# A change to a kernel

A Trainium2 kernel in raw Bass. Each change is traced through the code before it is run; then its result is given, and at the end why.

## The inputs

From the reference program:

~~~python
D_MODEL = 1024
BATCH = 1
SEQ = 256
DEPTH = 1
HEAD_DIM = 64
NSA_HEADS = 8
NSA_GROUPS = 2
NSA_HPG = NSA_HEADS // NSA_GROUPS
CMP_LEN = 32
CMP_STRIDE = 16
CMP_HIDDEN = 256
SEL_BLOCK = 64
SEL_TOPN = 16
WINDOW = 512
SB_HEADS = 8
Q_BLOCK = 128
ROPE_THETA = 10000.0
PEER_HEADS = 8
PEER_NKEYS = 128
PEER_N_EXPERTS = PEER_NKEYS * PEER_NKEYS
PEER_QDIM = 256
PEER_TOPK = 16
PEER_CHUNK = 128
EPS = 1e-6
NEG = -1e30
NSA_W = NSA_HEADS * HEAD_DIM
KV_W = NSA_GROUPS * HEAD_DIM
SB_W = SB_HEADS * HEAD_DIM
IN_WIDTH = NSA_W + 6 * KV_W + 3 * NSA_HEADS + 3 * SB_W + 2 * D_MODEL
kernel_name = "hybrid_nsa_stickbreaking_peer_block"
_drawn_inputs = setup_inputs
def setup_inputs(seed: int = 0) -> dict:
    key = jax.random.key(seed)
    ks = jax.random.split(key, 20)
    f = jnp.float32
    nrm = lambda k, shape, sc: jax.random.normal(k, shape, f) * sc
    L = DEPTH
    return {
        "x": nrm(ks[0], (BATCH, SEQ, D_MODEL), 1.0),
        "norm1_g": 1.0 + nrm(ks[1], (L, D_MODEL), 0.02),
        "w_in": nrm(ks[2], (L, D_MODEL, IN_WIDTH), D_MODEL ** -0.5),
        "q_norm_g": 1.0 + nrm(ks[3], (L, HEAD_DIM), 0.02),
        "k_norm_g": 1.0 + nrm(ks[4], (L, 3, HEAD_DIM), 0.02),
        "cmp_pos_k": nrm(ks[5], (L, CMP_LEN, HEAD_DIM), 0.1),
        "cmp_pos_v": nrm(ks[6], (L, CMP_LEN, HEAD_DIM), 0.1),
        "cmp_k_w1": nrm(ks[7], (L, CMP_LEN * HEAD_DIM, CMP_HIDDEN), (CMP_LEN * HEAD_DIM) ** -0.5),
        "cmp_k_w2": nrm(ks[8], (L, CMP_HIDDEN, HEAD_DIM), CMP_HIDDEN ** -0.5),
        "cmp_v_w1": nrm(ks[9], (L, CMP_LEN * HEAD_DIM, CMP_HIDDEN), (CMP_LEN * HEAD_DIM) ** -0.5),
        "cmp_v_w2": nrm(ks[10], (L, CMP_HIDDEN, HEAD_DIM), CMP_HIDDEN ** -0.5),
        "w_branch_nsa": nrm(ks[11], (L, NSA_W, D_MODEL), NSA_W ** -0.5),
        "w_branch_sb": nrm(ks[12], (L, SB_W, D_MODEL), SB_W ** -0.5),
        "w_out": nrm(ks[13], (L, D_MODEL, D_MODEL), D_MODEL ** -0.5),
        "norm2_g": 1.0 + nrm(ks[14], (L, D_MODEL), 0.02),
        "peer_w_query": nrm(ks[15], (L, D_MODEL, PEER_HEADS * PEER_QDIM), D_MODEL ** -0.5),
        "peer_subkeys": nrm(ks[16], (L, 2, PEER_NKEYS, PEER_QDIM // 2), (PEER_QDIM // 2) ** -0.5),
        "peer_u": nrm(ks[17], (L, PEER_N_EXPERTS, D_MODEL), D_MODEL ** -0.5),
        "peer_v": nrm(ks[18], (L, PEER_N_EXPERTS, D_MODEL), 0.5),
    }
def setup_inputs(seed=0):
    import zlib
    import numpy as np
    out = dict(_drawn_inputs(seed))
    spreads = {}
    factors = {'q_norm_g': 4.612, 'k_norm_g': 5.526, 'cmp_pos_k': 2.995}
    for name, (base, spread) in spreads.items():
        noise = np.random.default_rng([zlib.crc32(name.encode()), seed]).standard_normal(out[name].shape)
        drawn = base * np.exp(spread * noise) if base else spread * noise
        out[name] = __import__('jax').numpy.asarray(drawn.astype(out[name].dtype))
    for name, factor in factors.items():
        out[name] = (out[name] * factor).astype(out[name].dtype)
    return out
~~~

## The kernel

This version passes the check below. Parts that the changes do not touch are left out, as marked.

~~~python
from contextlib import ExitStack
import numpy as np
import concourse.bass as bass
from concourse import mybir
F32 = mybir.dt.float32
F32R = mybir.dt.float32r
U32 = mybir.dt.uint32
ALU = mybir.AluOpType
ACT = mybir.ActivationFunctionType
AXX = mybir.AxisListType.X
P = 128
D = 1024
T = 256
TB = T // P
# ... lines 15 to 60 left out
def build(nc, x_d, wpre_d, u_d, v_d, par_d, cst_d, kep_d, out_d):
    with ExitStack() as ctx:
# ... lines 63 to 66 left out
        bank = [ctx.enter_context(nc.psum_tensor(f"bank{i}", [P, 512], F32)) for i in range(8)]
# ... lines 68 to 97 left out
        out_parts_v = ((0, 0, 512), (0, 512, 512), (1, 0, 512), (1, 512, 512))
# ... lines 99 to 106 left out
        h = carve(TB * D).rearrange("p (b d) -> p b d", b=TB)
# ... lines 108 to 119 left out
        xs = carve(TB * D).rearrange("p (b d) -> p b d", b=TB)
# ... lines 121 to 186 left out
        tile_used = sem("tile_used")
        dve_step = sem("dve_step")
        act_step = sem("act_step")
        N = {}
        def S(name):
            if name not in N:
                N[name] = sem(name)
            return N[name]
        def is_split(n):
            return n not in T_W1
        def splits(n):
            return n - sum(w < n for w in T_W1)
        def slot(n):
            return splits(n) % SPLIT
        def slot_user(n):
            m = n - 1
            while not is_split(m) or splits(m) > splits(n) - SPLIT:
                m -= 1
            return m
        def branch_tile(i):
            return T_BR + max(2 * i - 1, 0)
        def out_tile(i):
            return T_BR + min(2 * i + 2, 15)
        def mix_splits(i):
            first = branch_tile(i) + SPLIT
            return range(first, first + (1 if i == 0 else 3 if i == 7 else 2))
        def each_tile(eng, count, body):
            steps = count // UNROLL
            if steps > 1:
                with eng.Fori(0, steps) as i:
                    for j in range(UNROLL):
                        body(i, j)
                for j in range(count - steps * UNROLL):
                    body(steps, j)
            else:
                for j in range(count):
                    body(0, j)
        block = ctx.enter_context(nc.Block())
        @block.sync
        def _(sp):
            for f in range(2):
                c = slice(f * 512, (f + 1) * 512)
                sp.dma_start(h[:, 0, c], x_d[0:P, c]).then_inc(x0_in[f], 16)
            for f in range(2):
                c = slice(f * 512, (f + 1) * 512)
                sp.dma_start(h[:, 1, c], x_d[P:2 * P, c]).then_inc(x1_in[f], 16)
            def load(slot, src):
                sp.dma_start(raw[:, slot, :], src).then_inc(loaded[slot], 16)
            load(0, wpre_d[0])
            load(1, wpre_d[1])
            sp.dma_start(par, par_d).then_inc(par_in, 16)
            load(2, wpre_d[2])
            sp.dma_start(cst, cst_d).then_inc(cst_in, 16)
            load(3, wpre_d[3])
            w1_between = {5: (0, 1), 10: (2,), 11: (3,), 12: (4, 5), 13: (6, 7)}
            for n in range(RING, T_QSB + RING):
                if is_split(n):
                    sp.wait_ge(lo_done, splits(n) - RING + 1)
                    load(splits(n) % RING, wpre_d[n])
                for z in w1_between.get(n, ()):
                    sp.dma_start(w1[:, z, :], wpre_d[T_W1[z]]).then_inc(w1_in[z], 16)
            def stream(src, first, at_, count):
                def one(i, j):
                    sp.wait_ge(lo_done, i * UNROLL + splits(first + at_ + j - RING + 1))
                    load(splits(first + at_ + j) % RING,
                         src[bass.ds(i * UNROLL + (at_ + j), 1)].rearrange("a p c -> (a p) c"))
                each_tile(sp, count, one)
            begin = T_QSB + RING
            stream(wpre_d, 0, begin, T_WQ + 8 - begin)
            sp.wait_ge(S("h_sum"), 2 * TB)
            for b in range(TB):
                sp.dma_start(out_d[b * P:(b + 1) * P, :], h[:, b, :]).then_inc(S("h_saved"), 16)
            stream(wpre_d, 0, T_WQ + 8, N_PRE - T_WQ - 8)
            stream(u_d, N_PRE, 0, NBLK)
            stream(v_d, N_PRE + NBLK, 0, HALF)
            sp.wait_ge(S("h_saved"), 16 * TB)
            sp.wait_ge(tile_used, N_PRE + NBLK + T // 32)
# ... lines 264 to 273 stand in the diff
                pe.wait_ge(hi_done, splits(n + 1))
                pe.wait_ge(lo_done, splits(n + 1))
            def tposed(n, out):
                need(n)
                s = slot(n)
                for k in range(KT):
                    xh, xl = (xhi[:, k, :], xlo[:, k, :]) if n < T_WQ else (xqh[k], xql[k])
                    wh, wl = hi[:, s, k * P:(k + 1) * P], lo[:, s, k * P:(k + 1) * P]
                    pe.matmul(out, wh, xh, start=(k == 0), stop=False)
                    pe.matmul(out, wh, xl, start=False, stop=False)
                    m = pe.matmul(out, wl, xh, start=False, stop=(k == KT - 1))
                m.then_inc(tile_used, 1)
            def two_tiles_x_high_first(n, out, low_out, m, out_m, low_out_m, x_ready, both_m=None):
                need(n)
                xx = [(xhi[:, k, :], xlo[:, k, :]) if n < T_WQ else (xqh[k], xql[k]) for k in range(KT)]
                s, sm = slot(n), slot(m)
                own_low = low_out is not out
                def x_low(k):
                    pe.wait_ge(S("xlo_ready"), x_ready + k + 1)
                    return pe.matmul(low_out, hi[:, s, k * P:(k + 1) * P], xx[k][1], start=own_low and k == 0,
                                     stop=(k == KT - 1), skip_group_check=True)
                for k, (xh, _) in enumerate(xx):
                    pe.wait_ge(S("xhi_ready"), x_ready + k + 1)
                    pe.matmul(out, hi[:, s, k * P:(k + 1) * P], xh, start=(k == 0), stop=False, skip_group_check=True)
                    pe.matmul(out, lo[:, s, k * P:(k + 1) * P], xh, start=False, stop=own_low and k == KT - 1,
                              skip_group_check=True)
                for k in range(4):
                    x_low(k)
                pe.wait_ge(hi_done, splits(m + 1))
                if own_low:
                    pe.matmul(both_m, hi[:, sm, 0:P], xq[0], start=True, stop=False, skip_group_check=True)
                for k, (xh, _) in enumerate(xx):
                    if k or not own_low:
                        pe.matmul(out_m, hi[:, sm, k * P:(k + 1) * P], xh, start=(k == 0), stop=False,
                                  skip_group_check=True)
                for k in range(4, KT):
                    done = x_low(k)
                done.then_inc(tile_used, 1)
                for k, (_, xl) in enumerate(xx):
                    if k or not own_low:
                        pe.matmul(low_out_m, hi[:, sm, k * P:(k + 1) * P], xl, start=False,
                                  stop=own_low and k == KT - 1, skip_group_check=True)
                pe.wait_ge(lo_done, splits(m + 1))
                for k, (xh, _) in enumerate(xx):
                    done = pe.matmul(out_m, lo[:, sm, k * P:(k + 1) * P], xh, start=False, stop=(k == KT - 1),
                                     skip_group_check=True)
                done.then_inc(tile_used, 1)
            def tposed_low_last(n, out):
                s = slot(n)
                pe.wait_ge(hi_done, splits(n + 1))
                xx = [(xhi[:, k, :], xlo[:, k, :]) if n < T_WQ else (xqh[k], xql[k]) for k in range(KT)]
                for k, (xh, xl) in enumerate(xx):
                    wh = hi[:, s, k * P:(k + 1) * P]
                    pe.matmul(out, wh, xh, start=(k == 0), stop=False)
                    pe.matmul(out, wh, xl, start=False, stop=False)
                pe.wait_ge(lo_done, splits(n + 1))
                for k, (xh, _) in enumerate(xx):
                    m = pe.matmul(out, lo[:, s, k * P:(k + 1) * P], xh, start=False, stop=(k == KT - 1))
                m.then_inc(tile_used, 1)
            def query_tile(n, out):
                need(n)
                s = slot(n)
                for k in range(KT):
                    wh, wl = hi[:, s, k * P:(k + 1) * P], lo[:, s, k * P:(k + 1) * P]
                    if k < len(xq):
                        pe.matmul(out, wh, xq[k], start=(k == 0), stop=False, skip_group_check=True)
                    else:
                        pe.matmul(out[:, 0:T], wh, xqh[k], start=False, stop=False, skip_group_check=True)
                        pe.matmul(out[:, T:2 * T], wh, xql[k], start=False, stop=True, skip_group_check=True)
                    m = pe.matmul(out[:, 0:T], wl, xqh[k], start=False, stop=(k == KT - 1), skip_group_check=True)
                m.then_inc(tile_used, 1)
            def normal(n, i, outs):
                need(n)
                s = slot(n)
                for b in range(TB):
                    for kk in range(2):
                        k = 2 * i + kk
# ... lines 351 to 364 left out
            def transpose_h():
                for k in range(KT):
                    if k % 4 == 0:
                        pe.wait_ge(S("h_sum"), TB * (k // 4 + 1))
                    for b in range(TB):
# ... lines 370 to 373 left out
            def rstd_rows():
                pe.wait_ge(S("xs_ready"), 3)
                for b in range(TB):
# ... lines 377 to 406 left out
            def gate_logits_T():
                pe.wait_ge(S("gn_exp"), 1)
                pe.wait_ge(S("tok"), 2)
                for b in range(TB):
# ... lines 411 to 454 left out
            for s in range(4):
                for b in range(TB):
# ... lines 457 to 460 left out
            for a in range(4):
                for b in range(TB):
# ... lines 463 to 474 left out
            rows = (slice(0, HD), slice(HD, P))
            def scores(p, br):
# ... lines 477 to 484 left out
                for c0, q_, w_ in ((0, slice(0, P), P), (P, slice(P, T), T)):
                    for i, r in enumerate(rows):
                        m = pe.matmul(bank[4 + i][:, c0:c0 + w_], qT[r, p, q_], kT[r, 2 * br + g, 0:w_],
                                      start=True, stop=True)
                if br == 0:
                    for b in range(TB):
                        for i, r in enumerate(rows):
# ... lines 492 to 494 left out
            def sticks(p):
# ... lines 496 to 499 left out
                for i, r in enumerate(rows):
                    pe.matmul(z_bank[i][:, 0:T], ksbT[r, p, 0:P], qsbT[r, p, :], start=True, stop=True)
                for i, r in enumerate(rows):
# ... lines 503 to 510 left out
            def probs_T(p, i):
# ... lines 512 to 524 left out
                for b in range(TB):
# ... lines 526 to 536 left out
            def by_values(p):
# ... lines 538 to 540 left out
                for br in range(2):
                    vcol = slice((2 * br + g) * HD, (2 * br + g + 1) * HD)
                    p0 = 384 * br
                    for i, r in enumerate(rows):
                        pe.matmul(bank[3][r, 0:T], vsw[:, 0, vcol], pT[i][:, p0:p0 + T], start=(br == 0), stop=False)
                    for i, r in enumerate(rows):
                        pe.matmul(bank[3][r, P:T], vsw[:, 1, vcol], pT[i][:, p0 + T:p0 + 384], start=False, stop=False)
                for i, r in enumerate(rows):
# ... lines 549 to 552 left out
                for i, r in enumerate(rows):
                    vcol = slice((2 * p + i) * HD, (2 * p + i + 1) * HD)
                    pe.matmul(bank[3][r, T:2 * T], vsb[:, 0, vcol], stick_a[:, i, 0:T], start=True, stop=False)
                for i, r in enumerate(rows):
                    vcol = slice((2 * p + i) * HD, (2 * p + i + 1) * HD)
# ... lines 558 to 604 left out
            for i in range(8):
# ... lines 606 to 614 left out
                for b in range(TB):
                    mh, ml = mixh[:, i % 2, b * P:(b + 1) * P], mixl[:, i % 2, b * P:(b + 1) * P]
                    three.append(((mh, hi), (mh, lo), (ml, hi)))
                if i < 7:
                    for b in range(TB):
                        for st_, (a_, w_) in enumerate(three[b]):
# ... lines 621 to 623 left out
                else:
                    for f in range(2):
                        for b in range(TB):
                            for st_, (a_, w_) in enumerate(three[b]):
# ... lines 628 to 632 left out
            def key_scores(j):
# ... lines 634 to 636 left out
                for p_ in range(2):
                    for b in range(TB):
# ... lines 639 to 713 left out
            for w, src in enumerate((i1f, i2f)):
                for b in range(TB):
# ... lines 716 to 718 left out
            for b in range(TB):
# ... lines 720 to 728 left out
            def v_tile(i, j, base, first=False, parts=None):
# ... lines 730 to 734 left out
                for b in range(TB):
# ... lines 736 to 740 left out
                    for st_, (a_, w_) in enumerate(three):
# ... lines 742 to 745 left out
            def last_two():
                for b, c, w in out_parts_v:
                    for j in (NBLK - 2, NBLK - 1):
# ... lines 749 to 755 left out
                        for st_, (a_, w_) in enumerate(((wh, hi), (wh, lo), (wl, hi))):
                            m = pe.matmul(bank[2 * b + c // 512][:, c % 512:c % 512 + w], a_, w_[:, s, c:c + w],
                                          start=False, stop=(j == NBLK - 1 and st_ == 2), skip_group_check=True)
                    m.then_inc(S("sum_ready"), 1)
# ... lines 760 to 768 left out
        def _(act):
# ... lines 770 to 795 left out
            for f in range(2):
                c = slice(f * 512, (f + 1) * 512)
# ... lines 798 to 800 left out
            for b in range(TB):
# ... lines 802 to 805 left out
                else:
                    for f in range(2):
                        c = slice(f * 512, (f + 1) * 512)
# ... lines 809 to 825 left out
            for b in range(TB):
                m = act.activation(nrm_a[:, b * T:(b + 1) * T], bank[6 + b][:, 0:T], ACT.Square)
            m.then_inc(S("sqk"), 1)
            for b in range(TB):
# ... lines 830 to 844 left out
            for b in range(TB):
# ... lines 846 to 906 left out
            def exps(p, i):
                act.wait_ge(S("negmax"), p + 1)
                for c, (c0, w_) in enumerate(((0, P), (P, T), (414, P), (414 + P, T), (384, NC_), (384 + NC_, NC_))):
# ... lines 910 to 972 left out
            for b in range(TB):
                act.wait_ge(S("h_sum"), TB + b + 1)
# ... lines 975 to 1046 left out
                if j % 2:
                    act.wait_ge(S("u_sum"), i * UNROLL + (base + j - 1 - LAG + 2 - WIDE_0))
                low_copy(i, j, base)
                if j % 2:
                    gelu_sums(i, j - 1, base)
            def u_step(i, j, base=0):
                loop_hi(i, N_PRE + base + j + SPLIT)
                gelu_pair(i, j, base)
            def u_step_g(i, j):
                squares_b(i, j, 2)
                loop_hi(i, N_PRE + HALF + j + SPLIT)
                relu_b(i, j, 2)
                gelu_pair(i, j, HALF)
            act.preload_act_table_set(GELU)
            act.wait_ge(S("h_saved"), 16 * TB)
            each_tile(act, WIDE_0, u_step)
            for t in range(WIDE_0, WIDE_0 + LAG):
                loop_hi(0, N_PRE + t + SPLIT)
                low_copy(0, t, 0)
            each_tile(act, WIDE_1 - WIDE_0 - LAG, u_step_wide)
            for t in range(WIDE_1, WIDE_1 + 2):
                loop_hi(0, N_PRE + t + SPLIT)
                act.wait_ge(S("u_sum"), 2 * (t - WIDE_1) + WIDE_1 - LAG + 2 - WIDE_0)
                gelu_sums(0, 2 * t - WIDE_1, 0)
            gelu_pair(0, WIDE_1 + 1, 0)
            each_tile(act, ROUTER - 2 - WIDE_1 - 2, lambda i, j: u_step(i, j, WIDE_1 + 2))
            act.preload_act_table_set(LN_EXP)
            act.wait_ge(S("router_d"), 1)
            for b in range(TB):
                of_b = gwt[:, b * P:(b + 1) * P]
                m = act.activation(of_b, of_b, ACT.Exp, scale=rs2[:, b:b + 1])
            m.then_inc(S("router_exp"), 1)
            act.preload_act_table_set(GELU)
            for j in range(ROUTER - 2, ROUTER):
                loop_hi(0, N_PRE + j + SPLIT)
            act.wait_ge(S("bank67_read"), 2)
            act.activation(gw2[:, :, 0], eT[:, 2, :], ACT.Copy).then_inc(S("gw2_hi"), 1)
            gelu_pair(0, ROUTER - 1, 0)
            for j in range(ROUTER, HALF):
                squares_b(0, j - ROUTER, 0)
                loop_hi(0, N_PRE + j + SPLIT)
                relu_b(0, j - ROUTER, 0)
                gelu_pair(0, j, 0)
            each_tile(act, HALF - 2, u_step_g)
            act.wait_ge(S("weighed"), 1 + NGRP // 2)
            w_hi_tokens(0, 0, "whi_tokens")
            loop_hi(0, N_PRE + 2 * HALF - 2 + SPLIT)
            squares_b(0, 0, NGRP)
            relu_b(0, 0, NGRP)
            act.wait_ge(S("weighed"), 1 + NGRP)
            w_hi_tokens(0, 1, "whi_done")
            for b in range(1, SPLIT - 1):
                w_hi(0, b)
            squares_b(0, 1, NGRP)
            relu_b(0, 1, NGRP)
            gelu_pair(0, HALF - 1, HALF)
            loop_hi(0, N_PRE + NBLK - 1 + SPLIT)
            def v_step_g(i, j):
                squares_b(i, j, NGRP + 2)
                w_hi(i, j + SPLIT - 1)
                relu_b(i, j, NGRP + 2)
                loop_hi(i, V0 + j + SPLIT)
            def v_step(i, j):
                loop_hi(i, V0 + HALF + j + SPLIT)
                w_hi(i, HALF + j + SPLIT)
            each_tile(act, HALF - SPLIT, v_step_g)
            squares_b(0, HALF - 1, NGRP)
            w_hi(0, HALF - 1)
            relu_b(0, HALF - 1, NGRP)
            loop_hi(0, V0 + HALF)
            loop_hi(0, V0 + HALF + 1)
            act.wait_ge(S("weighed"), 1 + NGRP + NGRP // 2)
            w_hi_tokens(HALF, 0, "whi_tokens")
            act.wait_ge(S("weighed"), 1 + 2 * NGRP)
            w_hi_tokens(HALF, 1, "whi_done")
            w_hi(0, HALF + 1)
# ... lines 1123 to 1128 stand in the diff
            def link(ins):
                own[0] += 1
                ins.then_inc(dve_step, 1)
                dve.wait_ge(dve_step, own[0])
            def split_lo(n):
                dve.wait_ge(hi_done, splits(n + 1))
                dve.tensor_tensor(lo[:, slot(n), :], raw[:, splits(n) % RING, :], hi[:, slot(n), :].bitcast(F32),
                                  ALU.subtract).then_inc(lo_done, 1)
            def sharpen(v, y, t):
                link(dve.tensor_tensor(t, y, y, ALU.mult))
                link(dve.tensor_tensor(t, t, v, ALU.mult))
                link(dve.tensor_scalar(t, t, -0.5, 1.5, ALU.mult, ALU.add))
                link(dve.tensor_tensor(y, y, t, ALU.mult))
            def var(ssq, v, y, n):
                link(dve.tensor_scalar(v, ssq, 1.0 / n, EPS, ALU.mult, ALU.add))
                dve.tensor_copy(y, v).then_inc(S("var"), 1)
            def norm_block(b):
                v, y, t = (st[:, c + b:c + b + 1] for c in (2, 8, 4))
                first, second = (st[:, 6 + 10 * b + f:7 + 10 * b + f] for f in range(2))
                dve.wait_ge(S("sq_half"), 2 * b + 1)
                dve.tensor_scalar(st[:, 12 + b:13 + b], first, 1.0 / D, EPS, ALU.mult, ALU.add).then_inc(S("part"), 1)
                dve.wait_ge(S("sq_half"), 2 * b + 2)
                dve.wait_ge(S("part"), b + 1)
                dve.tensor_scalar(v, second, 1.0 / D, st[:, 12 + b:13 + b], ALU.mult, ALU.add).then_inc(S("var0"), 1)
                dve.wait_ge(S("var0"), b + 1)
                dve.wait_ge(S("rs0"), b + 1)
                link(dve.scalar_tensor_tensor(t, v, y, y, ALU.mult, ALU.mult))
                link(dve.tensor_scalar(t, t, -0.5, 1.5, ALU.mult, ALU.add))
                if b == 0:
                    dve.wait_ge(kep_in, 16)
                dve.tensor_scalar(xs[:, b, 0:P], ident, y, t, ALU.mult, ALU.mult).then_inc(S("xs_ready"), 1)
            def norm_x():
                dve.wait_ge(S("sq"), 2)
                dve.wait_ge(S("xlo_ready"), KT)
                var(st[:, 0:2], st[:, 2:4], st[:, 8:10], D)
                dve.wait_ge(S("rs"), 4)
                sharpen(st[:, 2:4], st[:, 8:10], st[:, 4:6])
                for b in range(TB):
                    m = dve.tensor_scalar(xs[:, b, 0:P], ident, st[:, 8 + b:9 + b], None, ALU.mult)
                m.then_inc(S("xs_ready"), 1)
            def x_lo(k, which):
                dve.wait_ge(S("xhi_ready"), which * KT + 2 * (k // 2) + 2)
                xh, xl = (xhi[:, k, :], xlo[:, k, :]) if which == 0 else (xqh[k], xql[k])
                dve.scalar_tensor_tensor(xl, bank[4 + k // 2][:, (k % 2) * T:(k % 2 + 1) * T],
                                         (g1 if which == 0 else pv("g2"))[:, k:k + 1],
                                         xh.bitcast(F32), ALU.mult, ALU.subtract).then_inc(S("xlo_ready"), 1)
            dve.memset(zeros, 0.0).then_inc(S("zeros"), 1)
            dve.memset(eps, EPS).then_inc(S("eps"), 1)
            for b in range(TB):
                norm_block(b)
            split_lo(0)
            for k in range(KT):
                x_lo(k, 0)
            split_lo(1)
            dve.wait_ge(par_in, 16)
            dve.wait_ge(cst_in, 16)
            tok = stok[:, 0:960].rearrange("p (w j g c) -> p w j g c", w=2, j=16, g=2)
            def windows(w):
                dve.wait_ge(tile_used, w + 1)
                pos = pv("posk" if w == 0 else "posv")
                for g in range(NG):
                    for l2 in range(2):
                        src = bank[3 * w][g * HD:(g + 1) * HD, l2:T]
                        win = bass.AP(src.tensor, src.offset, [list(src.ap[0]), [2, 16], [16, NC_]])
                        r = slice(l2 * HD, (l2 + 1) * HD)
                        m = dve.tensor_tensor(tok[r, w, :, g, :], win,
                                              pos[r, :].unsqueeze(2).broadcast_to([HD, 16, NC_]), ALU.add)
                m.then_inc(S("tok"), 1)
            cosT = cv_("cos").rearrange("p (b d) -> p b d", b=2)
            sinT = cv_("sin").rearrange("p (b d) -> p b d", b=2)
            def tables(b):
                for dst_c, dst_s, g_ in [(gcq[:, b, :], gsq[:, b, :], pv("qg"))] + [
                        (gck[:, b, s, :], gsk[:, b, s, :], pv("kgs")[:, s * HD:(s + 1) * HD]) for s in range(2)]:
                    dve.tensor_tensor(dst_c, cosT[:, b, :], g_, ALU.mult)
                    dve.tensor_tensor(dst_s[:, 0:32], sinT[:, b, 0:32], g_[:, 32:64], ALU.mult)
                    m = dve.tensor_tensor(dst_s[:, 32:64], sinT[:, b, 32:64], g_[:, 0:32], ALU.mult)
# ... lines 1205 to 1221 left out
            def rotate(p_, n, a_, b_, src, y, gc, gs, outs, done):
# ... lines 1223 to 1228 left out
                for k, o in enumerate(outs):
                    m = dve.tensor_tensor(o, a_, b_, ALU.add)
# ... lines 1231 to 1238 left out
            def gate_values():
                dve.wait_ge(S("gnT_ready"), 1)
                link(dve.tensor_scalar(gsig.rearrange("p (b c) -> p b c", b=2),
                                       bank[3][:, 0:64].rearrange("p (b c) -> p b c", b=2)[:, :, 0:24], 1.0, None, ALU.add))
# ... lines 1243 to 1249 left out
            link(dve.tensor_reduce(st[:, 48:56], heads(nrm_a, 8), AXX, ALU.add))
# ... lines 1251 to 1254 left out
            for b in range(TB):
# ... lines 1256 to 1258 left out
                for s in range(2):
                    gc = gck[:, b, s, :].unsqueeze(1).broadcast_to([P, 2, HD])
                    gs = gsk[:, b, s, :].unsqueeze(1).broadcast_to([P, 2, HD])
                    two = slice(2 * s, 2 * s + 2)
# ... lines 1263 to 1266 left out
                for d_ in range(2):
                    m = dve.tensor_tensor(krdup[:, b, :, d_ * HD:(d_ + 1) * HD], a_, b_, ALU.add)
# ... lines 1269 to 1278 left out
            dve.tensor_reduce(st[:, 48:56], heads(nrm_a, 8), AXX, ALU.add)
            link(dve.tensor_reduce(st[:, 56:64], heads(nrm_q, 8), AXX, ALU.add))
# ... lines 1281 to 1284 left out
            for b in range(TB):
# ... lines 1286 to 1296 left out
            link(dve.tensor_reduce(st[0:NC_, 26:28], heads(nrm_c[0:NC_, :], 2), AXX, ALU.add))
# ... lines 1298 to 1310 left out
            def mask_scores(p, br):
# ... lines 1312 to 1316 left out
                for i in range(2):
                    m = dve.tensor_tensor(sm[q][:, i, 414 * br:414 * br + w_], bank[4 + i][:, 0:w_],
                                          cv_("mask")[:, 0:w_], ALU.add)
# ... lines 1320 to 1330 left out
            def stick_logs(p):
# ... lines 1332 to 1334 left out
                for i in range(2):
                    z_ = z_bank[i][:, 0:384]
                    dve.scalar_tensor_tensor(stick_x[:, i, :], z_, 0.0, stick_p[:, i, :], ALU.max, ALU.add)
                    m = dve.scalar_tensor_tensor(stick_m[:, i, :], z_, 0.0, stick_p[:, i, :], ALU.min, ALU.subtract)
                m.then_inc(S("z_read"), 1)
            def normalise(p, i):
# ... lines 1341 to 1344 left out
                for c, (c0, w_) in enumerate(((0, P), (P, T), (414, P), (414 + P, T), (384, NC_), (384 + NC_, NC_))):
# ... lines 1346 to 1355 left out
            for b in range(TB):
# ... lines 1357 to 1364 left out
            for p in range(4):
# ... lines 1366 to 1376 left out
                for i in range(2):
                    m = dve.tensor_tensor(stick_x[:, i, :], stick_m[:, i, :], z_bank[i][:, 0:384], ALU.add)
# ... lines 1379 to 1388 left out
            for z, (a, n, high, low) in enumerate(out_parts):
# ... lines 1390 to 1394 left out
            for i in range(8):
# ... lines 1396 to 1405 left out
                dve.tensor_tensor(mrg[:, q, 512:768], mrg[:, q, 0:T], mrg[:, q, T:512], ALU.add).then_inc(S("merged"), 1)
# ... lines 1407 to 1411 left out
            for f in range(2):
                for b in range(TB):
# ... lines 1414 to 1417 left out
                    c = slice(f * 512, (f + 1) * 512)
                    dve.tensor_tensor(h[:, b, c], h[:, b, c], bank[2 * b + f][:, :], ALU.add).then_inc(S("h_sum"), 1)
# ... lines 1420 to 1429 left out
            def query_splits():
                for i in range(NH):
                    split_lo(T_WQ + 2 * i + 3)
                    split_lo(T_WQ + 2 * i + 4)
                    for p_ in range(2):
                        dve.wait_ge(S("q_low"), 2 * i + p_ + 1)
                        q_ = qst[:, i % 2, p_ * T:(p_ + 1) * T]
                        m = dve.tensor_tensor(q_, q_, q_bank[i][p_][:, 0:T], ALU.add)
# ... lines 1438 to 1446 left out
            def chains(ops):
                first = own[0]
                for k, op in enumerate(ops):
# ... lines 1450 to 1453 left out
            def top16(pair, w_):
                ops = [lambda s_=s_, v_=v_: dve.max(v_[:, 0:8], s_) for s_, v_, _ in pair]
                ops += [lambda s_=s_, v_=v_, i_=i_: dve.max_index(i_[:, 0:8], v_[:, 0:8], s_) for s_, v_, i_ in pair]
                ops += [lambda c=c, s_=s_, v_=v_: dve.match_replace(stg2[c][:, 0:w_], v_[:, 0:8], s_, -3e38)
                        for c, (s_, v_, _) in enumerate(pair)]
                ops += [lambda c=c, v_=v_: dve.max(v_[:, 8:16], stg2[c][:, 0:w_]) for c, (_, v_, _) in enumerate(pair)]
                ops += [lambda c=c, v_=v_, i_=i_: dve.max_index(i_[:, 8:16], v_[:, 8:16], stg2[c][:, 0:w_])
                        for c, (_, v_, i_) in enumerate(pair)]
                return ops
            def u_sum(t):
                dve.wait_ge(S("low_copied"), t - WIDE_0 + 1)
                e = big[:, t * T:(t + 1) * T]
                dve.tensor_tensor(e, (odd_bank if t % 2 else u_bank)[t // 2 % 3][:, 0:T], e, ALU.add).then_inc(S("u_sum"), 1)
# ... lines 1467 to 1473 left out
            def choose_keys(c):
                k2 = [slice((2 * c + p_) * 16, (2 * c + p_ + 1) * 16) for p_ in range(2)]
# ... lines 1476 to 1483 left out
            for z, c in enumerate(rest):
# ... lines 1485 to 1490 left out
            for c in range(0, 16, 2):
                cc = (c, c + 1)
                c16 = [slice(z * 16, z * 16 + 16) for z in cc]
# ... lines 1494 to 1509 left out
            def sum_picked(c):
                dve.wait_ge(S("picked"), 2 * (c + 1))
                for side, dst in enumerate((i1f, i2f)):
                    dve.tensor_reduce(dst[:, c * 16:c * 16 + 16], eq[c % 2][side], AXX, ALU.add).then_inc(S("key_numbers"), 1)
            for c in range(16):
                if c >= 2:
                    dve.wait_ge(S("key_numbers"), 2 * (c - 1))
                for side, pl in enumerate((caf, cbf)):
# ... lines 1518 to 1529 left out
            link(dve.tensor_reduce(smx[:, 0:16], g3, AXX, ALU.add))
            link(dve.reciprocal(smx[:, 16:32], smx[:, 0:16]))
            dve.tensor_tensor(g3, g3, smx[:, 16:32].unsqueeze(2).broadcast_to([P, 16, 16]), ALU.mult).then_inc(S("router"), 1)
            dve.wait_ge(S("keysT"), 1)
            dve.tensor_copy(eT[:, 0:2, :], bank[6][:, :].rearrange("p (w t) -> p w t", w=2)).then_inc(S("bank67_read"), 1)
            dve.wait_ge(S("bank67_read"), 1)
            by_block = big[:, :].rearrange("p (e t) -> p e t", t=T)
            def keys_equal(i, j, base):
                g = base + j
                e0 = 0 if g < NGRP else HALF
                if g >= 2:
                    dve.wait_ge(S("oneA_ready"), i * UNROLL + (g - 1))
                i1 = eT[:, 0, bass.ds(i * (4 * UNROLL) + 4 * (g % NGRP), 4)].unsqueeze(2).broadcast_to([P, 4, HALF])
                dve.tensor_tensor(same[:, g % 2, :, :], iota[:, e0:e0 + HALF].unsqueeze(1).broadcast_to([P, 4, HALF]),
                                  i1, ALU.is_equal).then_inc(S("same"), 1)
            def rows_a(i, j, base):
                g = base + j
                dve.wait_ge(S("same"), i * UNROLL + (g + 1))
                eq_ = same[:, g % 2, :, :].unsqueeze(2).broadcast_to([P, 4, 2, HALF])
                w_ = gw2[:, bass.ds(i * (4 * UNROLL) + 4 * (g % NGRP), 4), :].bitcast(F32)
                dve.tensor_tensor(oneA[:, g % 2, :, :, :], eq_, w_.unsqueeze(3).broadcast_to([P, 4, 2, HALF]),
                                  ALU.mult).then_inc(S("oneA_ready"), 1)
            def add_parts(i, j, base):
                g = base + j
                dve.wait_ge(S("g_ready"), i * UNROLL + (g + 1))
                dve.wait_ge(S("weighed"), i * UNROLL + (g + 1))
                parts = bank[6 + g % 2][:, :].rearrange("p (t r e) -> p e t r", t=4, r=2)
                dve.tensor_reduce(gsum[:, :, :], parts, AXX, ALU.add).then_inc(S("bank67_read"), 1)
            def weigh(i, j, base):
                g = base + j
                e0 = 0 if g < NGRP else HALF
                dve.wait_ge(S("bank67_read"), i * UNROLL + (g + 3))
                w4 = by_block[:, e0:e0 + HALF, bass.ds(i * (4 * UNROLL) + 4 * (g % NGRP), 4)]
                dve.tensor_tensor(w4, gsum[:, :, :], w4, ALU.mult).then_inc(S("weighed"), 1)
            keys_equal(0, 0, 0)
            dve.wait_ge(S("routerT"), 1)
            dve.tensor_copy(eT[:, 2, :], bank[7][:, 0:T]).then_inc(S("bank67_read"), 1)
            spread(ROUTER)
            dve.wait_ge(S("bank67_read"), 2)
            dve.wait_ge(S("gw2_hi"), 1)
            link(dve.tensor_tensor(gw2[:, :, 1], eT[:, 2, :], gw2[:, :, 0].bitcast(F32), ALU.subtract))
            rows_a(0, 0, 0)
            keys_equal(0, 1, 0)
            loop_lo(0, N_PRE + ROUTER + SPLIT)
            rows_a(0, 1, 0)
            keys_equal(0, 2, 0)
            for j in range(ROUTER + 1, HALF):
                loop_lo(0, N_PRE + j + SPLIT)
            dve.wait_ge(S("bank45_read"), NH + HALF // 2)
            dve.tensor_copy(gsum[:, 0, 0:1], eT[:, 2, 0:1]).then_inc(S("weighed"), 1)
            def group_step(i, j, base, keys=True, rows=True):
                add_parts(i, j, base)
                if keys:
                    keys_equal(i, j, base + 3)
                weigh(i, j, base)
                if rows:
                    rows_a(i, j, base + 2)
            def u_step_g(i, j):
                group_step(i, j, 0)
                loop_lo(i, N_PRE + HALF + j + SPLIT)
            each_tile(dve, NGRP - 4, u_step_g)
            for j in range(NGRP - 4, NGRP - 1):
                u_step_g(0, j)
            group_step(0, NGRP - 1, 0)
            V0 = N_PRE + NBLK
            add_parts(0, 0, NGRP)
            keys_equal(0, 0, NGRP + 3)
            dve.wait_ge(S("bank45_read"), NH + NBLK // 2)
            weigh(0, 0, NGRP)
            rows_a(0, 0, NGRP + 2)
            loop_lo(0, N_PRE + NBLK - 1 + SPLIT)
            def v_step_g(i, j):
                group_step(i, j, NGRP + 1)
                loop_lo(i, V0 + j + SPLIT)
            each_tile(dve, NGRP - 4, v_step_g)
            for j in range(NGRP - 4, NGRP - 1):
                group_step(0, j, NGRP + 1, keys=False, rows=j == NGRP - 4)
                loop_lo(0, V0 + j + SPLIT)
# ... lines 1608 to 1615 stand in the diff
        def _(pool):
            msb = cv_("msb").unsqueeze(1).broadcast_to([P, 2, 384])
            for p in range(4):
                if p:
                    pool.wait_ge(S("z_read"), p + 1)
                    pool.wait_ge(S("after"), p)
                    pool.tensor_tensor(stick_l, stick_x, msb, ALU.mult).then_inc(S("l_masked"), 1)
                pool.wait_ge(S("x_exp"), p + 1)
                if p:
                    pool.wait_ge(S("osb"), p)
                pool.tensor_tensor(stick_a, stick_x, msb, ALU.mult).then_inc(S("a_ready"), 1)
            def xn_lo(k):
                pool.wait_ge(S("xn_hi"), k + 1)
                pool.tensor_tensor(xlo[:, k, :], xn[:, k % 2, :], xhi[:, k, :].bitcast(F32),
                                   ALU.subtract).then_inc(S("xn_lo"), 1)
            pool.wait_ge(S("rB"), 1)
            for k in range(KT):
                if k >= 2:
                    pool.wait_ge(S("xn_lo"), k - 1)
                pool.tensor_tensor(xn[:, k % 2, :], xqh[k].bitcast(F32), xql[k].bitcast(F32), ALU.add).then_inc(S("xn_sum"), 1)
                if k:
                    xn_lo(k - 1)
                pool.wait_ge(S("xn_sum"), k + 1)
                pool.tensor_tensor(xn[:, k % 2, :], xn[:, k % 2, :], rB, ALU.mult).then_inc(S("xn"), 1)
            xn_lo(KT - 1)
            pool.wait_ge(S("keys_chosen"), 1)
            for c in range(16):
                if c >= 4:
                    pool.wait_ge(S("pairs_chosen"), c - 3)
                s1 = tkv[:, c * 32:c * 32 + 16].unsqueeze(2).broadcast_to([P, 16, 16])
                s2 = tkv[:, c * 32 + 16:c * 32 + 32].unsqueeze(1).broadcast_to([P, 16, 16])
                pool.tensor_tensor(stg[c % 4].rearrange("p (a b) -> p a b", a=16), s1, s2,
                                   ALU.add).then_inc(S("pair_sums"), 1)
            for c in range(16):
                for side in range(2):
                    pool.wait_ge(S("placed"), 2 * c + side + 1)
                    e3 = eqt[c % 2][side].rearrange("p (k a) -> p k a", k=16)
                    at_ = c * 32 + 16 * side
                    pool.tensor_tensor(e3, e3, tki[:, at_:at_ + 16].unsqueeze(1).broadcast_to([P, 16, 16]),
                                       ALU.mult).then_inc(S("picked"), 1)
            V0 = N_PRE + NBLK
            def w_lo(i, b):
                s = (V0 + b) % SPLIT
                pool.wait_ge(S("whi_done"), i * UNROLL + (b + 1))
                pool.tensor_tensor(auxl[:, s * T:(s + 1) * T], big[:, bass.ds(i * (UNROLL * T) + b * T, T)],
                                   auxh[:, s * T:(s + 1) * T].bitcast(F32), ALU.subtract).then_inc(S("wlo_done"), 1)
            def w_lo_tokens(b, tb, ready, count, done):
                pool.wait_ge(S(ready), count)
                c0 = (V0 + b) % SPLIT * T + tb * P
                pool.tensor_tensor(auxl[:, c0:c0 + P], big[:, b * T + tb * P:b * T + (tb + 1) * P],
                                   auxh[:, c0:c0 + P].bitcast(F32), ALU.subtract).then_inc(S(done), 1)
            def w_lo_behind_rows(i, j):
                pool.wait_ge(S("oneA_ready"), i * UNROLL + (NGRP + SPLIT + j + 1))
                w_lo(i, SPLIT + j)
            w_lo_tokens(0, 0, "whi_tokens", 1, "wlo_tokens")
            w_lo_tokens(0, 1, "whi_done", 1, "wlo_done")
            for b in range(1, SPLIT):
                w_lo(0, b)
            each_tile(pool, HALF - SPLIT, w_lo_behind_rows)
            w_lo_tokens(HALF, 0, "whi_tokens", 2, "wlo_tokens")
            w_lo_tokens(HALF, 1, "whi_done", HALF + 1, "wlo_done")
            each_tile(pool, HALF - 1, lambda i, j: w_lo(i, HALF + 1 + j))
    return nc
def lay_out(a):
    f = np.float32
    win = a["w_in"][0]
    col = {}
    at = 0
    for name, n in (("q", 512), ("kc", 128), ("vc", 128), ("ks", 128), ("vs", 128), ("kw", 128), ("vw", 128),
                    ("gn", 24), ("qsb", 512), ("ksb", 512), ("vsb", 512), ("br", 2 * D)):
        col[name] = win[:, at:at + n]
        at += n
    assert at == win.shape[1]
    def stationary(w):
        return w.reshape(KT, P, -1, P).transpose(2, 1, 0, 3).reshape(-1, P, 1024)
    def moving(w):
        return w.reshape(4, 2, P, 512).transpose(0, 2, 1, 3).reshape(4, P, 1024)
    def compress(w):
        return w.reshape(4, 4, P, CH).transpose(0, 2, 1, 3).reshape(4, P, 1024)
    bn, bs, wo = a["w_branch_nsa"][0], a["w_branch_sb"][0], a["w_out"][0]
    both = np.concatenate([bn, bs], 0)
    br = stationary(both)
    wo = wo.reshape(8, P, D)
    mix = np.stack([br[0]] + [t for i in range(7) for t in (br[i + 1], wo[i])] + [wo[7]], 0)
    head = np.zeros((T_QSB, P, 1024), f)
    head[T_KC], head[T_VC] = stationary(col["kc"])[0], stationary(col["vc"])[0]
    head[list(T_KV)] = moving(np.concatenate([col["ks"], col["kw"], col["vs"], col["vw"]], 1))
    head[list(T_Q)] = moving(col["q"])
    head[list(T_W1)] = np.concatenate([compress(a["cmp_k_w1"][0]), compress(a["cmp_v_w1"][0])], 0)
    wpre = np.concatenate([
        head,
        stationary(col["qsb"]), stationary(col["ksb"]), moving(col["vsb"]), stationary(col["br"]),
        mix, stationary(a["peer_w_query"][0])], 0)
    assert wpre.shape[0] == N_PRE
    u = a["peer_u"][0].reshape(NBLK, P, KT, P).transpose(0, 3, 2, 1).reshape(NBLK, P, 1024)
    v = a["peer_v"][0].reshape(NBLK, P, D)
    par = np.zeros((P, NPAR), f)
    def put(name, x):
        at, n = PAR[name]
        par[:, at:at + n] = x
    put("g2", a["norm2_g"][0].reshape(KT, P).T)
    put("qg", a["q_norm_g"][0][None])
    put("kgc", a["k_norm_g"][0, 0][None])
    put("kgs", a["k_norm_g"][0, 1:3].reshape(1, 128))
    put("posk", a["cmp_pos_k"][0].reshape(16, P).T)
    put("posv", a["cmp_pos_v"][0].reshape(16, P).T)
    put("w2k", a["cmp_k_w2"][0].reshape(2, P, HD).transpose(1, 0, 2).reshape(P, 128))
    put("w2v", a["cmp_v_w2"][0].reshape(2, P, HD).transpose(1, 0, 2).reshape(P, 128))
    put("subk", a["peer_subkeys"][0].transpose(2, 0, 1).reshape(P, 256))
    put("gw", col["gn"].reshape(KT, P, 24).transpose(1, 0, 2).reshape(P, 192))
    return np.ascontiguousarray(wpre), np.ascontiguousarray(u), np.ascontiguousarray(v), par
def constants():
    f = np.float32
    cst, kep = np.zeros((P, NCST), f), np.zeros((P, NKEP), f)
    def put(name, x):
        at, n = CST[name]
        cst[:, at:at + n] = x
    half = HD // 2
    freqs = (f(10000.0) ** (-np.arange(half, dtype=f) / f(half))).astype(f)
    def table(pos):
        ang = pos.astype(f)[:, None] * freqs[None]
        c, s = np.cos(ang).astype(f), np.sin(ang).astype(f)
        return np.concatenate([c, c], 1), np.concatenate([-s, s], 1)
    c, s = table(np.arange(T))
    put("cos", c.reshape(TB, P, HD).transpose(1, 0, 2).reshape(P, 128))
    put("sin", s.reshape(TB, P, HD).transpose(1, 0, 2).reshape(P, 128))
    c, s = table(np.arange(P) * 16 + CL - 1)
    put("cosc", c)
    put("sinc", s)
    r, k = np.arange(P)[:, None], np.arange(P)[None]
    put("tri", np.where(r > k, -1.0, 0.0))
    put("ones", -1.0)
    causal = np.where(k <= r, 0.0, NEG)
    end = np.arange(NC_)[None] * 16 + CL - 1
    put("mask", np.concatenate([causal, np.zeros((P, P)), causal, np.where(end <= r, 0.0, NEG),
                                np.where(end <= r + P, 0.0, NEG)], 1))
    strict = np.where(r < k, 1.0, 0.0)
    put("msb", np.concatenate([strict, np.ones((P, P)), strict], 1))
    put("hasc", np.where(r >= CL - 1, 1.0, 0.0))
    put("fold", np.where(r % 32 == np.arange(32)[None], 1.0, 0.0))
    kep[:, KEP["ident"][0]:KEP["ident"][0] + P] = np.eye(P)
    kep[:, KEP["iota"][0]:KEP["iota"][0] + P] = k
    kep[:, KEP["iota16"][0]:KEP["iota16"][0] + 16] = np.arange(16)[None]
    return cst, kep
def kernel(**inputs):
# ... lines 1761 to 1769 left out
    args.append(nc.dram_tensor("out_d", (T, D), F32, kind="ExternalOutput").ap())
    build(nc, *args)
    r = run_bass_kernel_spmd(nc, [arrays], core_ids=[0])
    return r.results[0]["out_d"].reshape(1, T, D)
~~~

## The check

Each version is built for the chip and then run in the instruction-level simulator with its race detector on. The run must end, and the outputs must be finite and agree with the reference within bounds. A version can fail by a data race, a semaphore race, a deadlock, NaN or inf, wrong values, a read of memory that it has not written, or a refusal by the build. The simulator fills memory that was never written with NaN and refuses most reads of bytes that still belong to an earlier tile. The race detector takes semaphore waits and drains, with what follows from them, as order. Queue order serves between TensorE's matmuls and transposes, except in the row-tile case below; on another engine it does not order a compute instruction's write after an earlier compute instruction's read, whatever the distance. It also counts as data races, when nothing orders them, two engines on one PSUM bank and 32-partition quadrant, reads included; two matmuls from different row tiles of one tiling mode into one bank and quadrant; and two Pool instructions in which different Q7 cores both read or both write the same 16 partitions, the cores being counted from each operand's start partition. A wait on an engine's compute instruction covers its earlier compute instructions. Most reads of SBUF or PSUM bytes last written under another tensor's name are refused, padding included.

## Change 1, to the kernel above

~~~diff
--- before.py
+++ after.py
@@ -264,10 +264,10 @@
             for b in range(TB):
                 sp.dma_start(h[:, b, :], out_d[b * P:(b + 1) * P, :]).then_inc(S("h_back"), 16)
             stream(v_d, N_PRE + NBLK, HALF, HALF)
-            for z, (b, c, w) in enumerate(out_parts_v):
+            for z, (b, c, w) in enumerate(out_parts_v[:3] + ((1, 512, 256),)):
                 sp.wait_ge(S("out_ready"), z + 1)
                 sp.dma_start(out_d[b * P:(b + 1) * P, c:c + w], h[:, b, c:c + w]).then_inc(S("stored"), 16)
-            sp.wait_ge(S("stored"), 16 * len(out_parts_v))
+            sp.wait_ge(S("stored"), 16 * (len(out_parts_v) + 1))
         @block.tensor
         def _(pe):
             def need(n):
@@ -1123,6 +1123,8 @@
             loop_hi(0, V0 + HALF + 2)
             w_hi(0, HALF + 2)
             each_tile(act, HALF - SPLIT, v_step)
+            act.wait_ge(S("out_ready"), 5)
+            act.dma_start(out_d[P:2 * P, 768:1024], h[:, 1, 768:1024]).then_inc(S("stored"), 16)
         @block.vector
         def _(dve):
             own = [0]
@@ -1608,8 +1610,8 @@
             loop_lo(0, V0 + NGRP - 1 + SPLIT)
             each_tile(dve, HALF - SPLIT, lambda i, j: loop_lo(i, V0 + HALF + j + SPLIT))
             dve.wait_ge(S("h_back"), 16 * TB)
-            for z, (b, c, w) in enumerate(out_parts_v):
-                dve.wait_ge(S("sum_ready"), z + 1)
+            for z, (b, c, w) in enumerate(out_parts_v[:3] + ((1, 512, 256), (1, 768, 256))):
+                dve.wait_ge(S("sum_ready"), min(z + 1, 4))
                 dve.tensor_tensor(h[:, b, c:c + w], h[:, b, c:c + w], bank[2 * b + c // 512][:, c % 512:c % 512 + w],
                                   ALU.add).then_inc(S("out_ready"), 1)
         @block.gpsimd
~~~

### Trace

1. The diff, hunk by hunk.
 - Sync queue: the final store loop now walks `out_parts_v[:3] + ((1, 512, 256),)`, which is four parts with the last narrowed. The closing wait becomes `16 * (len(out_parts_v) + 1)`. It touches `h`, `out_d`, `out_ready` and `stored`.
 - Scalar queue: after the last `each_tile` come a wait `out_ready >= 5` and a DMA of `h[:, 1, 768:1024]` to `out_d[P:2 * P, 768:1024]`, incrementing `stored` by 16.
 - Vector queue: the last sums run over five parts, waiting on `sum_ready` at `min(z + 1, 4)`. They touch `h`, banks 0 to 3 and `out_ready`.

2. Coverage of the result. `out_parts_v` is (0,0,512), (0,512,512), (1,0,512), (1,512,512). The sync loop stores the first three and (1,512,256), which is columns 512:768 of block 1. The scalar queue stores columns 768:1024 of rows 128:256. Source and destination are both 128 by 256. Together they cover all 1024 columns of both blocks, with no overlap and no gap.

3. Vector trips by hand.
 - z=0 uses bank 0, z=1 bank 1 and z=2 bank 2, each over 0:512.
 - z=3 has b=1, c=512: bank `2 * 1 + 512 // 512` = 3, columns 0:256.
 - z=4 has c=768: bank 2 + 1 = 3, and `768 % 512` = 256, so columns 256:512.

 The bank and column arithmetic holds. Each instruction has one PSUM input and one SBUF input, which is legal on VectorE, and `h` is written in place at identical addresses.

4. Does `sum_ready` reach what is awaited? In `last_two`, `m.then_inc(S("sum_ready"), 1)` sits at the level of `for j`, so there is one increment per part of the unchanged `out_parts_v`: four in all. The waits are 1, 2, 3, 4, 4. An unclamped 5 would have hung; `min(z + 1, 4)` prevents it. The fourth increment follows the last matmul into bank 3, covering both halves, so neither z=3 nor z=4 reads a bank that TensorE still writes. While z=2 reads bank 2, TensorE may be in bank 3, a different bank.

5. `out_ready` rises by one per vector instruction, 1 to 5, from one engine. Sync waits for 1, 2, 3 and 4, so its fourth DMA reads `h[:, 1, 512:768]` after z=3. The vector instruction z=4 may still be writing `h[:, 1, 768:1024]` then, but those bytes are disjoint from the DMA's source. The scalar wait of 5 comes after z=4 itself, so its DMA reads finished sums.

6. Can the scalar DMA reach `out_d` too early, given that the same rows earlier held saved `h`? The reload `sp.dma_start(h[:, b, :], out_d[b * P:(b + 1) * P, :])` increments `h_back`, and the vector engine waits for `16 * TB` = 32, both reloads in full, before its sums. `out_ready >= 5` therefore follows those reads of `out_d`. The saves into `out_d` precede the reloads through `sp.wait_ge(S("h_saved"), 16 * TB)`. The order therefore reaches the scalar queue through semaphores, without relying on DMA queue order.

7. Is `stored` a semaphore race, now that two queues increment it? The Trainium skill's DMA page warns that in-flight DMAs sharing a semaphore can satisfy a partial count with mixed engine completions. Here the only printed wait is for 16 * 5 = 80. The increments are 4 * 16 from sync and 16 from scalar, 80 exactly. No proper subset reaches 80, so only one set of increments can meet the wait, and it means that every byte has landed. Nothing clears it.

8. Deadlock? The scalar queue's new wait is its last work apart from the DMA, after the `each_tile(act, HALF - SPLIT, v_step)` that supplies the last high halves. TensorE and VectorE need nothing later from it. VectorE reaches z=4 without needing any final store, and sync's wait for 80 blocks no one. The chain TensorE, VectorE, scalar DMA, sync is acyclic. Sync also issues its four stores before that wait.

9. Legality of the new DMA: a plain fp32 SBUF to DRAM copy issued from the scalar queue is hardware-generated, by the same DMA page, with no cast or accumulate. Partition dim 0 steps rows, and each run is 1 KiB. The kernel cannot end early, since sync holds until `stored` is 80.

10. Weighing: no fault was found on any schedule. The riskiest new access is the scalar queue's read of `h[:, 1, 768:1024]` with its write to `out_d`; `act.wait_ge(S("out_ready"), 5)` closes it, backed by the vector wait on `h_back`. A small doubt remains over a semaphore fed by two queues, which the full-total wait answers. The forecast is a pass.

Verdict before the run: it passes the check (chance of passing: 94 in 100).

### Result

The version passed the check.

## Why change 1 passed

A near version was refused by the build:

~~~text
ValueError: I-10501 (InstTensorTensor): ins[1], tensor 'bank3', is in PSUM, which the Pool engine (nc.gpsimd) cannot read or write, and the compiler refuses it. Issue this instruction on nc.vector or nc.scalar, or give it a tensor in SBUF
  line 1777, in kernel: build(nc, *args)
  line 1617, in build: @block.gpsimd
  line 1683, in _: pool.tensor_tensor(h[:, 1, last], h[:, 1, last], bank[3][:, 320:512], ALU.add).then_inc(S("out_rest"), 1)
~~~

From that version to this one:

~~~diff
--- before.py
+++ after.py
@@ -265,5 +265,5 @@
                 sp.dma_start(h[:, b, :], out_d[b * P:(b + 1) * P, :]).then_inc(S("h_back"), 16)
             stream(v_d, N_PRE + NBLK, HALF, HALF)
-            for z, (b, c, w) in enumerate(out_parts_v[:3] + ((1, 512, 320),)):
+            for z, (b, c, w) in enumerate(out_parts_v[:3] + ((1, 512, 256),)):
                 sp.wait_ge(S("out_ready"), z + 1)
                 sp.dma_start(out_d[b * P:(b + 1) * P, c:c + w], h[:, b, c:c + w]).then_inc(S("stored"), 16)
@@ -1124,6 +1124,6 @@
             w_hi(0, HALF + 2)
             each_tile(act, HALF - SPLIT, v_step)
-            act.wait_ge(S("out_rest"), 1)
-            act.dma_start(out_d[P:2 * P, 832:1024], h[:, 1, 832:1024]).then_inc(S("stored"), 16)
+            act.wait_ge(S("out_ready"), 5)
+            act.dma_start(out_d[P:2 * P, 768:1024], h[:, 1, 768:1024]).then_inc(S("stored"), 16)
         @block.vector
         def _(dve):
@@ -1611,6 +1611,6 @@
             each_tile(dve, HALF - SPLIT, lambda i, j: loop_lo(i, V0 + HALF + j + SPLIT))
             dve.wait_ge(S("h_back"), 16 * TB)
-            for z, (b, c, w) in enumerate(out_parts_v[:3] + ((1, 512, 320),)):
-                dve.wait_ge(S("sum_ready"), z + 1)
+            for z, (b, c, w) in enumerate(out_parts_v[:3] + ((1, 512, 256), (1, 768, 256))):
+                dve.wait_ge(S("sum_ready"), min(z + 1, 4))
                 dve.tensor_tensor(h[:, b, c:c + w], h[:, b, c:c + w], bank[2 * b + c // 512][:, c % 512:c % 512 + w],
                                   ALU.add).then_inc(S("out_ready"), 1)
@@ -1678,8 +1678,4 @@
             w_lo_tokens(HALF, 1, "whi_done", HALF + 1, "wlo_done")
             each_tile(pool, HALF - 1, lambda i, j: w_lo(i, HALF + 1 + j))
-            pool.wait_ge(S("h_back"), 16 * TB)
-            pool.wait_ge(S("sum_ready"), 4)
-            last = slice(832, 1024)
-            pool.tensor_tensor(h[:, 1, last], h[:, 1, last], bank[3][:, 320:512], ALU.add).then_inc(S("out_rest"), 1)
     return nc
 def lay_out(a):
~~~

The place that could most easily have broken is the add for block 1's last columns, because that operand lies in PSUM bank 3. Here it stays on VectorE as the fifth part, `(1, 768, 256)`, reading `bank[3]` columns 256:512.

The near version gave columns 832:1024 to `pool.tensor_tensor(h[:, 1, last], h[:, 1, last], bank[3][:, 320:512], ALU.add)`. The build refused it: `ins[1], tensor 'bank3', is in PSUM`, which the Pool engine cannot read. The rule comes from that message, and the Trainium skill's PSUM page says the same: GpSimd cannot touch PSUM. Removing those Pool lines and extending the vector loop removes the cause.

The counts then hold. `sum_ready` shows four increments, so `min(z + 1, 4)` asks 1, 2, 3, 4, 4. The vector loop raises `out_ready` to 5, which `act.wait_ge(S("out_ready"), 5)` meets. `stored` collects 4 × 16 + 16 = 80, equal to `16 * (len(out_parts_v) + 1)`. An unclamped wait for 5 would, by the printed increments, never be met (not run).

On a chip. No chip run of this version is shown, and a pass in the simulator leaves that open.

The trace in hindsight. The forecast was right. Steps 3 and 4 decided it: step 3 puts both bank 3 halves on VectorE with one PSUM input each, and step 4 finds four `sum_ready` increments under waits 1, 2, 3, 4, 4. Step 7's sum of 80 recounts correctly. Step 4 rests in part on left-out lines inside `last_two`, though the increment is printed. The pass settles step 10's doubt over `stored` being raised from two queues, for the checker.

To carry over. When the final sum of a PSUM result is split so its tail can be stored from another queue, check that every engine given a piece can read PSUM, and recount the producer's increments against the new number of parts.
